# A change to a kernel

A Trainium2 kernel in Tile for eight cores. Each change is traced through the code before it is run; then its result is given, and at the end why.

## The inputs

From the reference program:

~~~python
D_MODEL = 1024
BATCH = 1
SEQ = 256
DEPTH = 1
CHUNK = 64
Q_BLOCK = 128
RWKV_WIDTH = D_MODEL // 2
RWKV_HEAD = 64
RWKV_HEADS = RWKV_WIDTH // RWKV_HEAD
DECAY_LORA = 64
AAA_LORA = 64
GATE_LORA = 128
DIFF_WIDTH = D_MODEL - RWKV_WIDTH
DIFF_HEAD = 64
DIFF_HEADS = DIFF_WIDTH // (2 * DIFF_HEAD)
MEM_LEN = 256
XATTN_HEADS = 4
XATTN_HEAD = D_MODEL // XATTN_HEADS
N_EXPERTS = 32
TOP_K = 4
D_FF = D_MODEL
SWIGLU_LIMIT = 7.0
SWIGLU_ALPHA = 1.702
MOE_BLOCK = 256
NORM_EPS = 1e-5
GN_EPS = 64e-5
RWKV_COL_SIZES = (RWKV_WIDTH, RWKV_WIDTH, RWKV_WIDTH, DECAY_LORA, AAA_LORA, GATE_LORA)
SHIFT_COLS = sum(RWKV_COL_SIZES)
IN_COLS = SHIFT_COLS + 3 * DIFF_WIDTH
kernel_name = "hybrid_rwkv7_diffattn_moe_block"
~~~

The reference program's inputs, by name, type and shape, before any split over the cores:

~~~text
x: bfloat16 [1, 256, 1024]
mem: bfloat16 [1, 256, 1024]
norm1_g: bfloat16 [1, 1024]
w_in: bfloat16 [1, 1024, 3328]
mu_shift: bfloat16 [1, 1792]
w0: bfloat16 [1, 512]
w2: bfloat16 [1, 64, 512]
a0: bfloat16 [1, 512]
a2: bfloat16 [1, 64, 512]
g2: bfloat16 [1, 128, 512]
k_k: bfloat16 [1, 512]
k_a: bfloat16 [1, 512]
r_k: bfloat16 [1, 8, 64]
lnx_g: bfloat16 [1, 512]
lnx_b: bfloat16 [1, 512]
lam_q1: bfloat16 [1, 64]
lam_k1: bfloat16 [1, 64]
lam_q2: bfloat16 [1, 64]
lam_k2: bfloat16 [1, 64]
subln_g: bfloat16 [1, 128]
w_out: bfloat16 [1, 1024, 1024]
norm2_g: bfloat16 [1, 1024]
mem_norm_g: bfloat16 [1, 1024]
wq_x: bfloat16 [1, 1024, 1024]
wkv_x: bfloat16 [1, 1024, 2048]
wo_x: bfloat16 [1, 1024, 1024]
norm3_g: bfloat16 [1, 1024]
router_w: bfloat16 [1, 1024, 32]
router_b: bfloat16 [1, 32]
moe_w1: bfloat16 [1, 32, 1024, 2048]
moe_b1: bfloat16 [1, 32, 2048]
moe_w2: bfloat16 [1, 32, 1024, 1024]
moe_b2: bfloat16 [1, 32, 1024]
final_g: bfloat16 [1024]
~~~

## The kernel

This version passes the check below. Parts that the changes do not touch are left out, as marked.

~~~python
import math
import ml_dtypes
import numpy as np
import concourse.bass as bass
from concourse import mybir
F32 = mybir.dt.float32
BF = mybir.dt.bfloat16
F16 = mybir.dt.float16
FR = mybir.dt.float32r
ACT = mybir.ActivationFunctionType
ALU = mybir.AluOpType
AX = mybir.AxisListType
G8 = [list(range(8))]
C3 = ("core_a", "core_b", "hbm")
KAP = math.exp(-0.5)
CAP = 64
def input_shard_spec():
    return {
        "w2": (None, None, C3),
        "a2": (None, None, C3),
        "g2": (None, None, C3),
        "w0": (None, C3),
# ... lines 23 to 34 left out
def const_table():
    cols, off = [], {}
    def add(name, a):
        a = np.asarray(a, np.float32)
        full = np.zeros((128, a.shape[1]), np.float32)
        full[: a.shape[0]] = a
        off[name] = (sum(c.shape[1] for c in cols), a.shape[1])
        cols.append(full)
    i = np.arange(128)
    r, c = i[:, None], i[None, :]
    same = lambda n: (r // n) == (c // n)
# ... lines 46 to 71 left out
    add("iota", np.tile(np.where(np.arange(64) < CAP, np.arange(64) + 1, -1000)[None, :], (128, 1)))
# ... lines 73 to 78 left out
def kernel(tc, ins, outs):
    nc = tc.nc
    out = outs[0]
    V, S, P, T = nc.vector, nc.scalar, nc.gpsimd, nc.tensor
# ... lines 83 to 90 left out
    idram = nc.inline_tensor(np.concatenate([eye, dup], 1).astype(np.float16), name="itab")
    nsp = coff["split"]
    with (
        tc.tile_pool(name="keep", bufs=1) as kp,
        tc.tile_pool(name="w", bufs=4) as wp,
        tc.tile_pool(name="psA", bufs=5, space=bass.MemoryType.PSUM) as psA,
        tc.tile_pool(name="psB", bufs=3, space=bass.MemoryType.PSUM) as psB,
    ):
        def pa(shape=(128, 512), dt=F32, name="pa"):
            return psA.tile(list(shape), dt, name=name, tag="pa")
        def pb(shape=(128, 512), dt=F32, name="pb"):
            return psB.tile(list(shape), dt, name=name, tag="pb")
        kp0 = kp
        cstB = kp.tile([128, ctab.shape[1] - nsp], BF, name="cstB")
        def C(name, p0=0, p1=128):
            o, w = coff[name]
            return cstA[p0:p1, o : o + w] if o < nsp else cstB[p0:p1, o - nsp : o - nsp + w]
        pool_p1 = tc.tile_pool(name="p1", bufs=1)
        p1 = pool_p1.__enter__()
        cstA = p1.tile([128, nsp], BF, name="cstA")
        lda, ldp = nc.scalar.dma_start, nc.gpsimd.dma_start
        chain = []
        def gate(d, src):
            tc.add_manual_dep(
                d.ins, src.ins.name,
                mybir.DependencyInfo(mybir.DependencyClass.Sync, mybir.DependencyReason.DATA), reason="issue order",
            )
        def ld(depth=4, /, **kw):
            d = nc.sync.dma_start(**kw)
            if len(chain) >= depth:
                gate(d, chain[-depth])
            chain.append(d)
            return d
        lds = nc.sync.dma_start
        onef = kp.tile([128, 128], F32, name="onef")
        V.memset(onef[:], 1.0)
        warm = kp.tile([1, 1], F32, name="warm")
        V.memset(warm[:], 0.0)
        S.activation(warm[:], warm[:], ACT.Exp)
        xt = kp.tile([128, 2, 1024], BF, name="xt")
        x = ins["x"]
        itab = kp.tile([128, 256], F16, name="itab_s")
        i16 = itab[:, 0:128]
        g1b = p1.tile([128, 1024], BF, name="g1b", tag="gain")
# ... lines 135 to 139 left out
        wA = p1.tile([128, 8, 832], BF, name="wA")
        pid2 = pid_sp // 2
        def ldw(dst, n, src, depth=4):
            ld(depth, out=wA[:, :, dst : dst + n], in_=win[:, :, bass.ds(src, n)])
# ... lines 144 to 148 left out
        lora = p1.tile([128, 2, 64], BF, name="lora")
        colb = kp.tile([128, 12], BF, name="colb")
        colc = kp.tile([128, 2], BF, name="colc")
# ... lines 152 to 169 left out
        g2w = p1.tile([128, 64], BF, name="g2w")
        ldp(out=colc[:, 0:1], in_=col(mu[1664:1792]))
        ldp(out=g2w[:], in_=ins["g2"][0])
        lamt = p1.tile([128, 4, 64], BF, name="lamt")
# ... lines 174 to 177 left out
        pool_pm = tc.tile_pool(name="pm", bufs=1, side="right")
        pm = pool_pm.__enter__()
        memt = pm.tile([128, 2, 1024], BF, name="memt")
        ld(out=memt[:], in_=ins["mem"][0].rearrange("(b p) f -> p b f", p=128))
        gmb = pm.tile([128, 1024], BF, name="gmb")
        ld(out=gmb[:], in_=ins["mem_norm_g"][0:1, :].partition_broadcast(128)[:, 0, :])
        wkv = ins["wkv_x"][0].rearrange("(k p) f -> p k f", p=128)
        wk = pm.tile([128, 8, 256], BF, name="wk")
        wv = pm.tile([128, 8, 256], BF, name="wv")
        ld(out=wk[:], in_=wkv[:, :, bass.ds(pid2 * 256, 256)])
        ld(out=wv[:], in_=wkv[:, :, bass.ds(pid2 * 256 + 1024, 256)])
        wout = p1.tile([128, 1024], BF, name="wout")
        ld(out=wout[0:64, :], in_=ins["w_out"][0, bass.ds(pid_sp * 64, 64), :])
        ld(out=wout[64:128, :], in_=ins["w_out"][0, bass.ds(pid_sp * 64 + 512, 64), :])
        wo = pm.tile([128, 2, 512], BF, name="wo")
        ld(out=wo[:], in_=ins["wo_x"][0].rearrange("(k p) f -> p k f", p=128))
        wq = kp.tile([128, 8, 256], BF, name="wq")
        ld(out=wq[:], in_=ins["wq_x"][0].rearrange("(k p) f -> p k f", p=128))
        g4 = pm.tile([4, 3, 256], BF, name="g4")
        for i, v in enumerate([ins["norm2_g"][0], ins["norm3_g"][0], ins["final_g"][:]]):
            lds(out=g4[:, i, :], in_=v.rearrange("(j f) -> j f", j=4))
        rw = kp.tile([128, 8, 32], BF, name="rw")
        lds(out=rw[:], in_=ins["router_w"][0].rearrange("(k p) f -> p k f", p=128))
        rbb = kp.tile([128, 32], BF, name="rbb")
        lds(out=rbb[:], in_=ins["router_b"][0:1, :].partition_broadcast(128)[:, 0, :])
        b1t = kp.tile([4, 2048], BF, name="b1t")
        lds(out=b1t[:], in_=ins["moe_b1"][0])
        b2t = kp.tile([32, 1024], BF, name="b2t")
# ... lines 206 to 208 left out
        def unit_tile(pool, key, tag):
            e, kind = key
            wunits[key] = pool.tile([128, 8, 1024], BF, name=f"wu{e}{kind}", tag=tag)
        def load_pieces(key, qs):
            e, kind = key
            t = wunits[key]
            src = {"g": w1d[e, :, 0:1024], "l": w1d[e, :, 1024:2048], "w": w2d[e]}[kind]
            src = src.rearrange("(k p) f -> p k f", p=128)
            for q in qs:
                if kind == "w":
                    ks, cs = slice(2 * (q % 4), 2 * (q % 4) + 2), slice(512 * (q // 4), 512 * (q // 4) + 512)
                else:
                    ks, cs = slice(q, q + 1), slice(0, 1024)
                ld(4, out=t[:, ks, cs], in_=src[:, ks, cs])
        def load_unit(pool, key, tag):
            unit_tile(pool, key, tag)
            load_pieces(key, range(8))
# ... lines 226 to 232 left out
        def rsqrt(out, xin, n, eps=None, floor=None):
            rsn[0] += 1
            nm = f"rq{rsn[0]}"
            ta = kp.tile([128, n], F32, name=nm + "a")
            tb = kp.tile([128, n], F32, name=nm + "b")
            tp = kp.tile([128, n], F32, name=nm + "p")
            tx = kp.tile([128, n], F32, name=nm + "x")
# ... lines 240 to 258 left out
        def bc3(ap, n):
            return ap.rearrange("p (o f) -> p o f", o=1).to_broadcast([128, n, 128])
        def stats_T(src, gain, dst, off, nm, mul, p1, after=None):
            ss = p1.tile([128, 2], F32, name=nm + "ss")
            rs = p1.tile([128, 2], F32, name=nm + "rs")
            dg = p1.tile([128, 2, 128], F32, name=nm + "dg", tag="dg")
            xgs = []
            for b in range(2):
                xg = p1.tile([128, 1024], F16, name=nm + f"xg{b}", tag=f"xg{b}")
                mul.tensor_tensor(xg[:], src[:, b, :], gain[:], op=ALU.mult)
                xgs.append(xg)
            for b in range(2):
                xg = xgs[b]
                sq = p1.tile([128, 1024], BF, name=nm + "sq", tag="nsq")
# ... lines 273 to 285 left out
            def bcast():
                ps = pb((128, 256), name=nm + "rb")
                T.matmul(ps[:], lhsT=onef[:], rhs=dg[:].rearrange("p a t -> p (a t)"), start=True, stop=True)
                return ps
            return rs, bcast
        xT1 = p1.tile([128, 8, 257], F16, name="xT1")
        V.memset(xT1[:, :, 0:1], 0.0)
        xrs, xrb = stats_T(xt, g1b, xT1, 1, "x", V, p1)
        def proj2m(c0s, name):
            ps = pa((128, len(c0s), 129), name=name)
            for i, c0 in enumerate(c0s):
                for k in range(8):
                    for h in range(2):
                        T.matmul(
                            ps[64 * h : 64 * h + 64, i, :], lhsT=wA[:, k, c0 : c0 + 64],
                            rhs=xT1[:, k, 128 * h : 128 * h + 129],
                            start=(k == 0), stop=(k == 7), tile_position=(0, 64 * h), skip_group_check=True,
                        )
            return ps
        def proj2e(ps, name):
            n = ps.shape[1]
            t = p1.tile([128, n, 129], F32, name=name + "t")
            V.tensor_tensor(
                t[:], ps[:], rsH[:].rearrange("p (o f) -> p o f", o=1).to_broadcast([128, n, 129]), op=ALU.mult
            )
            return t
        def shift(t, i, m, name):
            a = p1.tile([128, 128], F32, name=name + "a", tag="sha", bufs=2)
            o = p1.tile([128, 128], F16, name=name)
            S.activation(a[:], t[:, i, 1:129], ACT.Copy, scale=omu[:, m : m + 1])
            V.scalar_tensor_tensor(o[:], t[:, i, 0:128], cf[:, m : m + 1], a[:], op0=ALU.mult, op1=ALU.add)
            return o
# ... lines 318 to 325 left out
        rsF = p1.tile([128, 257], F32, name="rsF")
        V.memset(rsF[:, 0:1], 0.0)
        rsH = p1.tile([128, 129], F32, name="rsH")
# ... lines 329 to 331 left out
        cf = kp.tile([128, 12], F32, name="cf")
        V.tensor_copy(cf[:], pdup[:])
        omu = kp.tile([128, 5], F32, name="omu")
        V.tensor_scalar(omu[:], cf[:, 0:5], -1.0, 1.0, op0=ALU.mult, op1=ALU.add)
        half = kp.tile([128, 2], F32, name="half")
        V.tensor_scalar(half[:], cf[:, 5:7], 0.5, None, op0=ALU.mult)
        omka = kp.tile([128, 1], F32, name="omka")
        V.tensor_scalar(omka[:], cf[:, 8:9], -1.0, 1.0, op0=ALU.mult, op1=ALU.add)
        blk = kp.tile([128, 2], FR, name="blk")
# ... lines 341 to 343 left out
        sqk = p1.tile([128, 128], FR, name="sqk")
# ... lines 345 to 348 left out
        thw = p1.tile([128, 128], F16, name="thw")
# ... lines 350 to 360 left out
        inv = p1.tile([128, 2], F32, name="inv")
        rsqrt(inv[:], pss[:], 2, floor=1e-24)
        dgk = p1.tile([128, 2, 128], F32, name="dgk", tag="dg")
# ... lines 364 to 374 left out
        sg = p1.tile([128, 2, 128], F32, name="sg")
# ... lines 376 to 379 left out
        sc = p1.tile([128, 2, 128], F32, name="sc")
        V.tensor_tensor_scan(sc[:, 0, :], C("reset"), sig, 0.0, op0=ALU.mult, op1=ALU.add)
        V.tensor_tensor(sc[:, 1, :], sc[:, 0, :], sig, op=ALU.subtract)
        ep = p1.tile([128, 2, 128], F32, name="ep")
        en = p1.tile([128, 128], F32, name="en")
        S.activation(en[:], sc[:, 0, :], ACT.Exp, scale=KAP)
        S.activation(ep[:], sc[:], ACT.Exp, scale=-KAP)
        k2 = p1.tile([128, 128], F32, name="k2")
        V.tensor_scalar(k2[:], a_, cf[:, 8:9], omka[:], op0=ALU.mult, op1=ALU.add)
        V.tensor_tensor(k2[:], k2[:], k_[:], op=ALU.mult)
        KR = p1.tile([128, 2, 128], FR, name="KR")
        Kh = p1.tile([128, 128], FR, name="Kh")
        V.tensor_tensor(Kh[:], k2[:], en[:], op=ALU.mult)
        V.tensor_tensor(KR[:, 1, :], r_[:], ep[:, 0, :], op=ALU.mult)
        kap = p1.tile([128, 128], F32, name="kap")
        V.scalar_tensor_tensor(kap[:], k_[:], cf[:, 7:8], pinv[:], op0=ALU.mult, op1=ALU.mult)
        V.tensor_tensor(KR[:, 0, :], kap[:], ep[:, 1, :], op=ALU.mult)
        bb = p1.tile([128, 128], F32, name="bb")
        V.tensor_tensor(bb[:], kap[:], a_, op=ALU.mult)
        Bh = p1.tile([128, 128], FR, name="Bh")
        V.tensor_tensor(Bh[:], bb[:], en[:], op=ALU.mult)
        F4 = p1.tile([128, 3, 128], F16, name="F4")
# ... lines 402 to 406 left out
        gm = p1.tile([128, 2, 4, 128], F16, name="gm")
        N_ = p1.tile([128, 2, 2, 128], F16, name="N1", tag="NN", bufs=2)
        B1 = p1.tile([128, 2, 128], F16, name="B1")
        B2 = p1.tile([128, 2, 128], F16, name="B2")
# ... lines 411 to 426 left out
        Tc = p1.tile([128, 2, 2, 128], F16, name="T1", tag="TT", bufs=2)
        fl3 = lambda t: t[:].rearrange("p a b t -> p (a b) t")
        V.tensor_tensor(fl3(Tc), fl3(N_), bc3(i16, 4), op=ALU.add)
# ... lines 430 to 442 left out
        tk = p1.tile([128, 4, 2, 64], F16, name="tk")
        S.copy(tk[:].rearrange("p q j t -> p q (j t)"), ptk[:])
        tz = p1.tile([128, 2, 2, 64], F16, name="tz")
# ... lines 446 to 448 left out
        RH = p1.tile([128, 2, 2, 64], F16, name="RH")
# ... lines 450 to 454 left out
        def l2(t, a):
            return t[:, a].rearrange("p b t -> p (b t)")
        for lev in range(3):
# ... lines 458 to 462 left out
            Nn = p1.tile([128, 2, 2, 128], F16, name=f"N{2 << lev}", tag="NN", bufs=2)
            V.tensor_copy(Nn[:, 0], pu[:])
            S.copy(Nn[:, 1], pl[:])
            N_ = Nn
# ... lines 467 to 472 left out
            Tn = p1.tile([128, 2, 2, 128], F16, name=f"T{2 << lev}", tag="TT", bufs=2)
# ... lines 474 to 476 left out
        for lev, Bm in enumerate((B1, B2)):
# ... lines 478 to 480 left out
            Pm = p1.tile([128, 2, 128], F16, name=f"Pm{lev}")
            V.tensor_scalar(Pm[:, 0, :], pp[:, 0, :], -1.0, None, op0=ALU.mult)
            S.activation(Pm[:, 1, :], pp[:, 1, :], ACT.Copy, scale=-1.0)
            Tn = p1.tile([128, 2, 2, 128], F16, name=f"Tm{lev}", tag="TT", bufs=2)
# ... lines 485 to 501 left out
        nWG = p1.tile([128, 2, 2, 64], F16, name="nWG")
# ... lines 503 to 509 left out
        CT = {}
# ... lines 511 to 517 left out
        ctt = p1.tile([128, 64], F16, name="ctt")
        H = [None] * 4
        for c in range(3):
# ... lines 521 to 540 left out
            Hn = p1.tile([128, 64], F16, name=f"H{c + 1}")
            V.tensor_copy(Hn[o, :], ph[o, :])
            H[c + 1] = Hn[o, :]
        QT = p1.tile([128, 128], F16, name="QT")
        V.tensor_tensor(QT[:], pq[:], KR[:, 1, :], op=ALU.add)
        rkb = p1.tile([128, 128], FR, name="rkb")
# ... lines 547 to 549 left out
        bon = p1.tile([128, 2], F32, name="bon")
        V.tensor_copy(bon[:], pbon[:])
        bvt = p1.tile([128, 2, 64], F16, name="bvt")
# ... lines 553 to 559 left out
        qz = p1.tile([128, 2, 256], F16, name="qz")
        V.memset(qz[0:64, 1, :], 0.0)
        V.memset(qz[64:128, 0, :], 0.0)
        kd = p1.tile([128, 256], F16, name="kd")
        def proj(c0, m, name):
            ps = pb((128, 256), name=name)
            for k in range(8):
                T.matmul(ps[0:m, :], lhsT=wA[:, k, c0 : c0 + m], rhs=xT1[:, k, 1:257], start=(k == 0), stop=(k == 7))
            return ps
# ... lines 569 to 573 left out
        gdt = p1.tile([128, 257], F32, name="gdt")
        V.tensor_tensor(gdt[:], pgd[:], rsF[:], op=ALU.mult)
        gdm = kp.tile([128, 2], F32, name="gdm")
        gate(V.tensor_copy(gdm[:, 0:1], colc[:, 0:1]), plw_i)
        gate(V.tensor_scalar(gdm[:, 1:2], colc[:, 0:1], -1.0, 1.0, op0=ALU.mult, op1=ALU.add), plw_i)
        sln = kp.tile([128, 1], F32, name="sln")
        gate(V.tensor_scalar(sln[64:128, :], colc[64:128, 1:2], 0.8, None, op0=ALU.mult), gram_inst)
        gda = p1.tile([128, 256], F32, name="gda")
        P.tensor_scalar(gda[:], gdt[:, 1:257], gdm[:, 1:2], None, op0=ALU.mult)
        V.scalar_tensor_tensor(gda[:], gdt[:, 0:256], gdm[:, 0:1], gda[:], op0=ALU.mult, op1=ALU.add)
        sgd = p1.tile([128, 256], F16, name="sgd")
# ... lines 585 to 588 left out
        gg = p1.tile([64, 256], F32, name="gg")
        S.copy(gg[:], pgg[0:64, :])
        yT = p1.tile([128, 256], F16, name="yT")
        mv = p1.tile([128, 2, 2], F32, name="mv")
        pys = []
        for j in range(2):
# ... lines 595 to 606 left out
            st = p1.tile([128, 6], F32, name=f"st{j}")
            V.bn_stats(st[:], py[:])
            V.bn_aggr(mv[:, j, :], st[:])
        rsy = p1.tile([128, 2], F32, name="rsy")
        rsqrt(rsy[:], mv[:, :, 1], 2, eps=64e-5)
        pyT = pa((64, 2, 256), F16, name="pyT")
        for j in range(2):
            yn = p1.tile([128, 64], F16, name=f"yn{j}")
# ... lines 615 to 617 left out
        o1 = p1.tile([64, 256], F32, name="o1")
# ... lines 619 to 621 left out
        vd = p1.tile([128, 2, 128], F16, name="vd")
# ... lines 623 to 631 left out
        lp = p1.tile([128, 2, 64], F32, name="lp")
        lv = lamt[:].rearrange("p (a b) f -> p a b f", b=2)
        gate(V.tensor_tensor(lp[:], lv[:, :, 0, :], lv[:, :, 1, :], op=ALU.mult), gram_inst)
        ls = p1.tile([128, 2], F32, name="ls")
        V.tensor_reduce(ls[:], lp[:], axis=AX.X, op=ALU.add)
        S.activation(ls[:], ls[:], ACT.Exp)
        nlam = p1.tile([128, 1], F32, name="nlam")
# ... lines 639 to 641 left out
        dsc = p1.tile([128, 2, 2], F32, name="dsc")
        V.tensor_scalar(dsc[:, 0, :], xrs[:], 0.125, None, op0=ALU.mult)
        V.tensor_scalar(dsc[:, 1, :], xrs[:], -0.125, None, op0=ALU.mult)
        oss = p1.tile([128, 2], F32, name="oss")
        ors = p1.tile([128, 2], F32, name="ors")
        ods, pscs = [], []
        pidh_v = pid_v % 2
        for i in range(2):
            nk = 128 * (i + 1)
            psc = pb((128, 2, 256), name="psc")
            for c in range(2):
                if i == 1:
                    T.matmul(
                        psc[:, c, 0:128], lhsT=qz[:, c, 128:256], rhs=kd[:, 0:128],
                        start=True, stop=True, skip_group_check=True,
                    )
                T.matmul(
                    psc[:, c, nk - 128 : nk], lhsT=qz[:, c, 128 * i : 128 * i + 128], rhs=kd[:, nk - 128 : nk],
                    start=True, stop=False, skip_group_check=True,
                )
                T.matmul(
                    psc[:, c, nk - 128 : nk], lhsT=um[0:1, 0:128], rhs=um[0:1, 128:256],
                    start=False, stop=True, skip_group_check=True,
                )
            pscs.append(psc)
        for i in range(2):
            nk = 128 * (i + 1)
            psc = pscs[i]
            mx = p1.tile([128, 2], F32, name=f"mx{i}")
            V.tensor_reduce(mx[:], psc[:, :, 0:nk], axis=AX.X, op=ALU.max)
            V.tensor_scalar(mx[:], mx[:], dsc[:, 1, i : i + 1], None, op0=ALU.mult)
            pe = p1.tile([128, 2, 256], F16, name=f"pe{i}")
            sm = p1.tile([128, 2], F32, name=f"sm{i}")
            for c in range(2):
                S.activation(
                    pe[:, c, 0:nk], psc[:, c, 0:nk], ACT.Exp, bias=mx[:, c : c + 1], scale=dsc[:, 0, i : i + 1],
                    accum_out=sm[:, c : c + 1],
                )
            V.reciprocal(sm[:], sm[:])
            V.tensor_tensor(sm[:, 1:2], sm[:, 1:2], nlam[:], op=ALU.mult)
            at = p1.tile([128, 256], F16, name=f"at{i}")
# ... lines 683 to 685 left out
            )
            pat = pb((128, 256), F16, name="pat")
            for kt in range(i + 1):
                T.transpose(pat[:, 128 * kt : 128 * kt + 128], at[:, 128 * kt : 128 * kt + 128], i16)
            aT = p1.tile([128, 256], F16, name=f"aT{i}")
            S.copy(aT[:, 0:nk], pat[:, 0:nk])
            po = pb((128, 128), name="po")
            for kt in range(i + 1):
                T.matmul(
                    po[:], lhsT=aT[:, 128 * kt : 128 * kt + 128], rhs=vd[:, kt, :], start=(kt == 0), stop=(kt == i)
                )
            od = p1.tile([128, 128], F32, name=f"od{i}")
            V.tensor_copy(od[:], po[:])
            osq = p1.tile([128, 128], F16, name=f"osq{i}")
            S.activation(osq[:], po[:], ACT.Square, scale=128.0**-0.5, accum_out=oss[:, i : i + 1])
            ods.append(od)
        rsqrt(ors[:], oss[:], 2, eps=1e-5)
        pot = pb((128, 256), F16, name="pot")
        for i in range(2):
            on = p1.tile([128, 64], F16, name=f"on{i}")
            V.tensor_scalar(on[:], ods[i][:, bass.ds(pidh_v * 64, 64)], ors[:, i : i + 1], None, op0=ALU.mult)
            T.transpose(pot[64:128, 128 * i : 128 * i + 128], on[:], i16)
        V.tensor_scalar(yT[64:128, :], pot[64:128, :], sln[64:128, :], None, op0=ALU.mult)
        own = kp.tile([128, 1], F32, name="own")
        oo = coff["own"][0]
        gate(V.tensor_copy(own[:], cstB[:, bass.ds(pid_v + oo - nsp, 1)]), kd_inst)
        sx = kp.tile([128, 2, 32], BF, name="sx")
        for b in range(2):
            V.tensor_scalar(sx[:, b, :], C(f"sum{b}"), own[:], None, op0=ALU.mult)
        s1 = kp.tile([128, 2, 1024], F16, name="s1")
        for b in range(2):
            for hf in range(2):
# ... lines 718 to 721 left out
                )
                (S.copy if hf else V.tensor_copy)(s1[:, b, 512 * hf : 512 * hf + 512], ps[:])
                out_i = oi
        gj = kp0.tile([128, 3, 256], BF, name="gj")
        for i in range(3):
            ps = pb((128, 256), name="pgj")
            gate(T.matmul(ps[:], lhsT=C("jrep", 0, 4), rhs=g4[:, i, :], start=True, stop=True), out_i)
            S.copy(gj[:, i, :], ps[:])
        memT = pm.tile([128, 8, 256], F16, name="memT")
        mrs, mrb = stats_T(memt, gmb, memT, 0, "m", P, pm, out_i)
        rsM = pm.tile([128, 256], F32, name="rsM")
        S.copy(rsM[:], mrb()[:])
        pool_p1.__exit__(None, None, None)
        h2 = kp.tile([128, 256], F32, name="h2")
        r3 = kp.tile([128, 8, 256], F16, name="r3")
        lg = kp.tile([128, 33], F32, name="lg")
        P.memset(lg[:], 0.0)
        lgr = kp.tile([128, 8, 33], F32, name="lgr")
        pool_w2 = tc.tile_pool(name="w2p", bufs=3, reuse_waits="tile")
        wp2 = pool_w2.__enter__()
        pool_p2 = tc.tile_pool(name="p2", bufs=1, reuse_waits="tile")
        kp = pool_p2.__enter__()
        r1 = kp.tile([128, 2, 1024], F16, name="r1")
        def alltoall(dst, src):
            fl = lambda t: (t if isinstance(t, bass.AP) else t[:]).rearrange("p b f -> p (b f)")
            with tc.collective(replica_groups=G8, shared_outs=[fl(dst)], sems=1) as cc:
                (recv,) = cc.sems
                inc = cc.remote_dma_broadcast_einops(
                    fl(dst), fl(src), remote_sem=recv, rearrange="R (S p) f -> S (R p) f"
                )
                cc.wait_inc(recv, inc, acquire=[fl(dst)])
                return cc.last_trigger
# ... lines 754 to 756 left out
        def row_rs(hsrc, nm):
            sq = p2.tile([128, 256], BF, name=nm + "sq")
            ssf = p2.tile([128, 1], F32, name=nm + "ss")
            S.activation(sq[:], hsrc[:], ACT.Square, accum_out=ssf[:])
            return rs_from(ssf, nm)
        def rs_from(ssf, nm):
            rs = p2.tile([128, 1], F32, name=nm + "rs")
            ps = pa((128, 1), name=nm + "ps")
            T.matmul(ps[:], lhsT=bjf[:], rhs=ssf[:], start=True, stop=True)
            rsqrt(rs[:], ps[:], 1, eps=1e-5)
            return rs
        bjf = kp0.tile([128, 128], F32, name="bjf")
        P.tensor_copy(bjf[:], C("bj"))
        def warm_pe(n, after, w=512):
            pw_ = pb((128, 512), name="pwarm")
            for i in range(n):
                m = T.matmul(pw_[:, 0:w], lhsT=i16, rhs=wunits[(0, "g")][:, 0, 0:w], start=True, stop=True)
                if i == 0:
                    gate(m, after)
        ph1_i = [None]
        def sum4(recv, pieces, extra=()):
            ps = pa((128, 256), name="psum4")
            for n, rh in enumerate(extra):
                T.matmul(ps[:], lhsT=i16, rhs=rh, start=(n == 0), stop=False, skip_group_check=True)
            for j in range(4):
                o = ps[32 * j : 32 * j + 32, :]
                mm = [(lh, rh) for lh, rh in pieces(j)]
                for n, (lh, rh) in enumerate(mm):
                    ph1_i[0] = T.matmul(o, lhsT=lh, rhs=rh, start=(n == 0 and not extra), stop=(n == len(mm) - 1), tile_position=(0, 32 * j), skip_group_check=True)
            return ps
        ph1 = sum4(
            r1,
            lambda j: [(sx[:, b, :], xt[:, b, 256 * j : 256 * j + 256]) for b in range(2)]
            + [(C(f"sum{b}"), r1[:, b, 256 * j : 256 * j + 256]) for b in range(2)],
        )
        h1n = kp.tile([128, 256], F16, name="h1n")
        V.tensor_tensor(h1n[:], ph1[:], gj[:, 0, :], op=ALU.mult)
        h1 = kp.tile([128, 256], F32, name="h1")
        S.copy(h1[:], ph1[:])
        def rowT(src, nm):
            ps = pa((128, 2, 128), F16, name=nm + "p")
            for k in range(2):
                T.transpose(ps[:, k, :], src[:, 128 * k : 128 * k + 128], i16)
            t = kp.tile([128, 2, 128], F16, name=nm)
            V.tensor_copy(t[:], ps[:])
            return t
        hT = rowT(h1n, "hT")
        HT = kp.tile([128, 8, 2, 4, 32], F16, name="HT")
        htf = HT[:].rearrange("p r k j t -> p r (k j t)")
        rs2 = row_rs(h1, "n2")
        rsx = kp.tile([128, 8, 1], F32, name="rsx")
# ... lines 808 to 818 left out
        kmT = kp0.tile([128, 2, 256], F16, name="kmT")
        vmT = pm.tile([128, 2, 256], F16, name="vmT")
        def mem_kv():
            for wt, dst in ((wk, kmT), (wv, vmT)):
                for d in range(2):
                    ps = pb((128, 256), name="pkv")
                    for k in range(8):
                        ki = T.matmul(
                            ps[:], lhsT=wt[:, k, 128 * d : 128 * d + 128], rhs=memT[:, k, :], start=(k == 0), stop=(k == 7)
                        )
                        if k == 0:
                            gate(ki, ph1_i[0])
                    if dst is kmT:
                        V.tensor_tensor(dst[:, d, :], ps[:], rsM[:], op=ALU.mult)
                    else:
                        S.copy(dst[:, d, :], ps[:])
        mem_kv()
        vp = kp0.tile([128, 2, 512], F16, name="vp")
        for kt in range(2):
            ps = pb((128, 512), name="pvp")
            for d in range(2):
                T.matmul(
# ... lines 841 to 844 left out
        pool_w3 = tc.tile_pool(name="w3", bufs=2, side="right", reuse_waits="tile")
        wp3 = pool_w3.__enter__()
        rsq_ = kp.tile([128, 2, 2], F32, name="rsq_")
        V.tensor_scalar(rsq_[:, 0, :], rsx[:, 0:2, 0], 0.0625, None, op0=ALU.mult)
        V.tensor_scalar(rsq_[:, 1, :], rsx[:, 0:2, 0], -0.0625, None, op0=ALU.mult)
        qT = kp.tile([128, 2, 256], F16, name="qT")
        for d in range(2):
            ps = pa((128, 256), name="pqx")
            for k in range(8):
# ... lines 854 to 858 left out
                )
            (S.copy if d else V.tensor_copy)(qT[:, d, :], ps[:])
        xm = kp.tile([128, 2], F32, name="xm")
        xe = kp.tile([128, 2, 256], F16, name="xe")
        xsum = kp.tile([128, 2], F32, name="xsum")
        xT = kp.tile([128, 2, 2, 128], F16, name="xT")
        s2 = kp.tile([128, 2, 512], F16, name="s2")
        r2 = kp.tile([128, 2, 512], F16, name="r2")
        pxss = []
        for b in range(2):
            pxs = pa((128, 256), name=f"pxs{b}")
            for d in range(2):
                px_i = T.matmul(
                    pxs[:], lhsT=qT[:, d, 128 * b : 128 * b + 128], rhs=kmT[:, d, :], start=(d == 0), stop=(d == 1)
                )
            pxss.append(pxs)
        warm_pe(10, px_i, 128)
        for b in range(2):
            bs = slice(b, b + 1)
            V.tensor_reduce(xm[:, bs], pxss[b][:], axis=AX.X, op=ALU.max)
            V.tensor_tensor(xm[:, bs], xm[:, bs], rsq_[:, 1, bs], op=ALU.mult)
            S.activation(
                xe[:, b, :], pxss[b][:], ACT.Exp, bias=xm[:, bs], scale=rsq_[:, 0, bs], accum_out=xsum[:, bs]
            )
            pxt = pb((128, 2, 128), F16, name="pxt")
            for kt in range(2):
                T.transpose(pxt[:, kt, :], xe[:, b, 128 * kt : 128 * kt + 128], i16)
            V.tensor_copy(xT[:, b], pxt[:])
            V.reciprocal(xsum[:, bs], xsum[:, bs])
# ... lines 888 to 897 left out
        h1h = kp.tile([128, 256], F16, name="h1h")
        P.tensor_copy(h1h[:], h1[:])
        h1l = kp.tile([128, 256], F16, name="h1l")
# ... lines 901 to 906 left out
        h2g = kp.tile([128, 256], F16, name="h2g")
        V.tensor_tensor(h2g[:], ph2[:], gj[:, 1, :], op=ALU.mult)
        rs3 = row_rs(ph2, "n3")
        xT3 = rowT(h2g, "xT3")
        S.copy(h2[:], ph2[:])
        rows = "R (i p) f -> S (R p) i f"
        plg = pb((128, 32), name="plg")
        R = slice(0, 32)
        for k in range(8):
# ... lines 916 to 925 left out
        mo = kp.tile([32, 8], F32, name="mo")
        V.max(mo[:], lg[R, 0:32])
        nmo = kp.tile([32, 1], F32, name="nmo")
        V.tensor_scalar(nmo[:], mo[:, 0:1], -1.0, None, op0=ALU.mult)
        ego = kp.tile([32, 32], F32, name="ego")
        S.activation(ego[:], lg[R, 0:32], ACT.Exp, bias=nmo[:])
        gso = kp.tile([32, 1], F32, name="gso")
        V.scalar_tensor_tensor(
            ego[:], lg[R, 0:32], mo[:, 3:4], ego[:], op0=ALU.is_ge, op1=ALU.mult, accum_out=gso[:]
        )
        V.reciprocal(gso[:], gso[:])
        g16 = kp.tile([32, 32], F16, name="g16")
        V.tensor_scalar(g16[:], ego[:], gso[:], None, op0=ALU.mult)
        pgo = pb((32, 32), F16, name="pgo")
        T.transpose(pgo[:], g16[:], itab[0:32, 0:32])
        gT = kp0.tile([32, 32], F16, name="gT")
        V.tensor_copy(gT[:], pgo[:])
        pool_p2.__exit__(None, None, None)
        kp = kp0
        with tc.tile_pool(name="m", bufs=1, reuse_waits="tile") as mp:
            p2 = kp = mp
# ... lines 947 to 954 left out
            def bias(es, kind):
                co = 0 if kind == "g" else 1024
                tl = [pa((128, 512), name="phh") for _ in range(2)]
                for hf in range(2):
                    for ei, e in enumerate(es):
                        T.matmul(
                            tl[hf][64 * ei : 64 * ei + 64, :], lhsT=e4[:, e, :],
                            rhs=b1t[:, co + 512 * hf : co + 512 * hf + 512],
                            start=True, stop=False, skip_group_check=True, tile_position=(0, 64 * ei),
                        )
                return tl
            tl0 = [bias((0, 1), kind) for kind in ("g", "l")]
            m8 = mp.tile([128, 2, 8], F32, name="m8")
# ... lines 968 to 970 left out
            mk = mp.tile([128, 2, 4], BF, name="mk")
            V.tensor_tensor(mk[:], lo, m8[:, :, 3:4].to_broadcast([128, 2, 4]), op=ALU.is_ge)
            ppos = pb((128, 2, 4), name="ppos")
            T.matmul(ppos[:, 0, :], lhsT=C("triu"), rhs=mk[:, 0, :], start=True, stop=True, skip_group_check=True)
            T.matmul(ppos[:, 1, :], lhsT=C("triu"), rhs=mk[:, 1, :], start=True, stop=False, skip_group_check=True)
            T.matmul(ppos[:, 1, :], lhsT=C("ones"), rhs=mk[:, 0, :], start=False, stop=True, skip_group_check=True)
            cnt = mp.tile([128, 1], mybir.dt.int32, name="cnt")
            posm = mp.tile([128, 8], F32, name="posm")
# ... lines 979 to 984 left out
            sel01 = mp.tile([128, 8, 64], BF, name="sel01")
            sel = mp.tile([128, 8, 64], F16, name="sel")
            def make_sel(pos):
                V.tensor_tensor(
                    sel01[:],
                    iota.rearrange("p (o f) -> p o f", o=1).to_broadcast([128, 8, 64]),
                    pos[:].rearrange("p (e o) -> p e o", o=1).to_broadcast([128, 8, 64]),
                    op=ALU.is_equal,
                )
                for b in range(2):
                    V.tensor_scalar(
                        sel[:, 4 * b : 4 * b + 4, :], sel01[:, 4 * b : 4 * b + 4, :], lgr[:, b, 32:33], None, op0=ALU.mult
                    )
            make_sel(posm)
            xg = mp.tile([128, 8, 256], F16, name="xg")
            sel2 = sel[:].rearrange("p (b e) f -> p b (e f)", b=2)
            def gather():
                for q in range(4):
                    ps = pb((128, 2, 256), name="pxg")
                    for bk in range(2):
                        for b in range(2):
                            T.matmul(
                                ps[:, bk, :], lhsT=r3[:, 2 * q + b, 128 * bk : 128 * bk + 128], rhs=sel2[:, b, :],
                                start=(b == 0), stop=(b == 1),
                            )
                    (S.copy if q % 2 else V.tensor_copy)(xg[:, 2 * q : 2 * q + 2, :], ps[:])
            gather()
            eo = mp.tile([128, 2, 8], F32, name="eo")
            nm8 = mp.tile([128, 2], F32, name="nm8")
            V.tensor_scalar(nm8[:], m8[:, :, 0], -1.0, None, op0=ALU.mult)
            gs = mp.tile([128, 2], F32, name="gs")
            lof = mp.tile([128, 2, 4], F32, name="lof")
            V.tensor_copy(lof[:], lo)
            for b in range(2):
                S.activation(eo[:, b, 0:4], lof[:, b, :], ACT.Exp, bias=nm8[:, b : b + 1])
                S.activation(eo[:, b, 4:8], m8[:, b, 0:4], ACT.Exp, bias=nm8[:, b : b + 1], accum_out=gs[:, b : b + 1])
            V.reciprocal(gs[:], gs[:])
            gl = mp.tile([128, 2, 4], F32, name="gl")
# ... lines 1023 to 1026 left out
            gsel = mp.tile([128, 8, 64], F16, name="gsel")
            h2h = kmT[:, 0, :]
            glh = mp.tile([128, 2, 4], F32, name="glh")
            V.tensor_scalar(glh[:], gl[:], 0.5, None, op0=ALU.mult)
            def make_gsel():
                P.tensor_tensor(
                    gsel[:], sel01[:],
                    glh[:].rearrange("p b (e o) -> p (b e) o", o=1).to_broadcast([128, 8, 64]), op=ALU.mult,
                )
            make_gsel()
            gate(P.tensor_copy(h2h, h2[:]), cnt_i)
            gsT = mp.tile([128, 2, 2, 128], F16, name="gsT")
            def slots_T(dst):
                pgs = pb((128, 2, 2, 128), F16, name="pgs")
                gsf = gsel[:].rearrange("p (b r e) f -> p b r (e f)", b=2, r=2)
                for pr in range(2):
                    for b in range(2):
                        T.transpose(pgs[:, pr, b, :], gsf[:, b, pr, :], i16)
                S.copy(dst, pgs[:])
            h16 = lambda ap: ap.bitcast(F16).rearrange("p (b f) -> p b f", b=2)
            sA = [h16(xt[:, hf, :]) for hf in range(2)]
            rA = [h16(wq[:, 4 * hf : 4 * hf + 4, :].rearrange("p a f -> p (a f)")) for hf in range(2)]
            sq4 = onef[:].bitcast(BF)
            ss4 = mp.tile([128, 1], F32, name="ss4")
            ph3 = psB.tile([128, 256], F32, name="ph3", tag="pb")
            def up(es, kind, wt, load=None, tl=None):
                if load is not None:
                    load(kind)
                tl = bias(es, kind) if tl is None else tl
                for k in range(8):
                    for hf in range(2):
                        for ei, e in enumerate(es):
                            T.matmul(
                                tl[hf][64 * ei : 64 * ei + 64, :], lhsT=xg[:, k, 64 * e : 64 * e + 64],
                                rhs=wt(e, kind)[:, k, 512 * hf : 512 * hf + 512],
                                start=False, stop=(k == 7), skip_group_check=True, tile_position=(0, 64 * ei),
                            )
                return tl
            def swish(tl, ths=None):
                r = []
                for hf in range(2):
                    gmn = mp.tile([128, 512], F32, name="gmn", tag="gmn", bufs=2)
                    V.tensor_scalar(gmn[:], tl[hf][:], 7.0, None, op0=ALU.min)
                    th = mp.tile([128, 512], F32, name="th", tag="th", bufs=2)[:] if ths is None else ths[hf]
                    S.activation(th, gmn[:], ACT.Tanh, scale=0.851)
                    V.scalar_tensor_tensor(th, th, 1.0, gmn[:], op0=ALU.add, op1=ALU.mult)
                    r.append(th)
                return r
            def gated(th, tl, acs=None):
                r = []
                for hf in range(2):
                    ln = mp.tile([128, 512], F32, name="ln", tag="ln", bufs=1)
                    V.tensor_scalar(ln[:], tl[hf][:], 7.0, -7.0, op0=ALU.min, op1=ALU.max)
                    ac = mp.tile([128, 512], F16, name="ac", tag="ac", bufs=2)[:] if acs is None else acs[hf]
                    V.scalar_tensor_tensor(ac, ln[:], 1.0, th[hf], op0=ALU.add, op1=ALU.mult)
                    r.append(ac)
                return r
            def act_T(acs, aT):
                for hf in range(2):
                    pt = pb((128, 4, 128), F16, name="pact")
                    for k in range(4):
                        T.transpose(pt[:, k, :], acs[hf][:, 128 * k : 128 * k + 128], i16)
                    S.copy(aT[:, 4 * hf : 4 * hf + 4, :], pt[:])
            aTs = [mp.tile([128, 8, 128], F16, name=f"aT_{i}") for i in range(2)]
            wu = lambda e, kind: wunits[(e, kind)]
            act_T(gated(swish(up((0, 1), "g", wu, tl=tl0[0])), up((0, 1), "l", wu, tl=tl0[1])), aTs[0])
            slots_T(gsT[:])
            th1 = swish(up((2, 3), "g", wu))
            ac1 = gated(th1, up((2, 3), "l", wu))
            def layer2(es, aT, y, hf, wt):
                cs = slice(512 * hf, 512 * hf + 512)
                ps = pa((128, 512), name="pyy")
                for k in range(8):
                    for ei, e in enumerate(es):
                        T.matmul(
                            ps[64 * ei : 64 * ei + 64, :], lhsT=aT[:, k, 64 * ei : 64 * ei + 64],
                            rhs=wt(e)[:, k, cs],
                            start=(k == 0), stop=(k == 7), skip_group_check=True, tile_position=(0, 64 * ei),
                        )
                S.copy(y[:, 512 * hf : 512 * hf + 256], ps[:, 0:256])
                V.tensor_copy(y[:, 512 * hf + 256 : 512 * hf + 512], ps[:, 256:512])
            ys = [vp[:].rearrange("p a f -> p (a f)"), mp.tile([128, 1024], F16, name="y1")[:]]
            for pr in range(2):
                es = (2 * pr, 2 * pr + 1)
                aT = aTs[pr]
                y = ys[pr]
                if pr == 1:
                    act_T(ac1, aTs[1])
                for hf in range(2):
                    cs = slice(512 * hf, 512 * hf + 512)
                    layer2(es, aT, y, hf, lambda e: wunits[(e, "w")])
                    if pr == 0:
                        continue
                    for b in range(2):
                        ps = pa((128, 512), name="pcb")
                        for q in range(2):
                            T.matmul(ps[:], lhsT=gsT[:, q, b, :], rhs=ys[q][:, cs], start=(q == 0), stop=(q == 1))
                        (S.copy if b else V.tensor_copy)(sA[hf][:, b, :], ps[:])
            with tc.If(big > CAP):
                wbuf = [wp2.tile([128, 8, 1024], BF, name=f"wx{i}", tag="wu2") for i in range(2)]
                def wx(e, kind):
                    src = {"g": w1d[e, :, 0:1024], "l": w1d[e, :, 1024:2048], "w": w2d[e]}[kind]
                    nc.sync.dma_start(out=wbuf[e % 2][:], in_=src.rearrange("(k p) f -> p k f", p=128))
                scr = wp2.tile([128, 8, 1024], BF, name="wx2", tag="wu2")
# ... lines 1131 to 1158 left out
            flat = lambda t: t.rearrange("p b f -> p (b f)")
            with tc.collective(replica_groups=G8, shared_outs=[flat(t) for t in rA], sems=2) as cc:
                incs = [
                    cc.remote_dma_broadcast_einops(
                        flat(rA[hf]), flat(sA[hf]), remote_sem=cc.sems[hf], rearrange="R (S p) f -> S (R p) f"
                    )
                    for hf in range(2)
                ]
                for hf in range(2):
                    cc.wait_inc(cc.sems[hf], incs[hf], acquire=[flat(rA[hf])])
            for hf in range(2):
                js = slice(64 * hf, 64 * hf + 64)
                for j in (2 * hf, 2 * hf + 1):
                    o = ph3[32 * j : 32 * j + 32, :]
                    kw = dict(tile_position=(0, 32 * j), skip_group_check=True)
                    T.matmul(o, lhsT=itab[:, 32 * j : 32 * j + 32], rhs=h2h, start=True, stop=False, **kw)
                    T.matmul(o, lhsT=gT[:], rhs=b2t[:, 256 * j : 256 * j + 256], start=False, stop=False, **kw)
                    for b in range(2):
                        T.matmul(
                            o, lhsT=C(f"sum{b}"), rhs=rA[hf][:, b, 256 * (j % 2) : 256 * (j % 2) + 256],
                            start=False, stop=(b == 1), **kw,
                        )
                S.activation(sq4[js, :], ph3[js, :], ACT.Square, accum_out=ss4[js, :])
            rs4 = rs_from(ss4, "n4")
            fin = mp.tile([128, 256], BF, name="fin")
            V.scalar_tensor_tensor(fin[:], ph3[:], rs4[:], gj[:, 2, :], op0=ALU.mult, op1=ALU.mult)
            r4 = s1[:].rearrange("p b (c f) -> p (b c) f", c=4).bitcast(BF)
            with tc.collective(replica_groups=G8, shared_outs=[r4], sems=1) as cc:
                (recv,) = cc.sems
                inc = cc.remote_dma_broadcast_einops(
                    r4, fin[:], remote_sem=recv, repeat="R (i p) f -> S (R p) i f", sizes={"p": 16}
                )
                cc.wait_inc(recv, inc, acquire=[r4])
# ... lines 1192 to 1200 left out
~~~

## The check

Each version is built for the chip and then run in the instruction-level simulator with its race detector on. The run must end, and the outputs must be finite and agree with the reference within bounds. A version can fail by a data race, a semaphore race, a deadlock, NaN or inf, wrong values, a read of memory that it has not written, or a refusal by the build. The simulator fills memory that was never written with NaN and refuses most reads of bytes that still belong to an earlier tile. Tile gives a tile its slot at its first write; tiles of one tag take their slots in the order in which the code first writes them, while other ready work may be reordered; a deadlock over slots is found when the kernel is built. The race detector takes semaphore waits and drains, with what follows from them, as order. Queue order serves between TensorE's matmuls and transposes, except in the row-tile case below; on another engine it does not order a compute instruction's write after an earlier compute instruction's read, whatever the distance. It also counts as data races, when nothing orders them, two engines on one PSUM bank and 32-partition quadrant, reads included; two matmuls from different row tiles of one tiling mode into one bank and quadrant; and two Pool instructions in which different Q7 cores both read or both write the same 16 partitions, the cores being counted from each operand's start partition. A wait on an engine's compute instruction covers its earlier compute instructions. Most reads of SBUF or PSUM bytes last written under another tensor's name are refused, padding included.

## Change 1, to the kernel above

~~~diff
--- before.py
+++ after.py
@@ -934,12 +934,8 @@
             ego[:], lg[R, 0:32], mo[:, 3:4], ego[:], op0=ALU.is_ge, op1=ALU.mult, accum_out=gso[:]
         )
         V.reciprocal(gso[:], gso[:])
-        g16 = kp.tile([32, 32], F16, name="g16")
+        g16 = kp0.tile([32, 32], F16, name="g16")
         V.tensor_scalar(g16[:], ego[:], gso[:], None, op0=ALU.mult)
-        pgo = pb((32, 32), F16, name="pgo")
-        T.transpose(pgo[:], g16[:], itab[0:32, 0:32])
-        gT = kp0.tile([32, 32], F16, name="gT")
-        V.tensor_copy(gT[:], pgo[:])
         pool_p2.__exit__(None, None, None)
         kp = kp0
         with tc.tile_pool(name="m", bufs=1, reuse_waits="tile") as mp:
@@ -1048,7 +1044,6 @@
             rA = [h16(wq[:, 4 * hf : 4 * hf + 4, :].rearrange("p a f -> p (a f)")) for hf in range(2)]
             sq4 = onef[:].bitcast(BF)
             ss4 = mp.tile([128, 1], F32, name="ss4")
-            ph3 = psB.tile([128, 256], F32, name="ph3", tag="pb")
             def up(es, kind, wt, load=None, tl=None):
                 if load is not None:
                     load(kind)
@@ -1091,6 +1086,19 @@
             wu = lambda e, kind: wunits[(e, kind)]
             act_T(gated(swish(up((0, 1), "g", wu, tl=tl0[0])), up((0, 1), "l", wu, tl=tl0[1])), aTs[0])
             slots_T(gsT[:])
+            pgo = pb((32, 32), F16, name="pgo")
+            T.transpose(pgo[:], g16[:], itab[0:32, 0:32])
+            gT = kp0.tile([32, 32], F16, name="gT")
+            V.tensor_copy(gT[:], pgo[:])
+            phb = pb((128, 256), name="phb")
+            T.matmul(phb[:], lhsT=i16, rhs=h2h, start=True, stop=False, skip_group_check=True)
+            for j in range(4):
+                T.matmul(
+                    phb[32 * j : 32 * j + 32, :], lhsT=gT[:], rhs=b2t[:, 256 * j : 256 * j + 256],
+                    start=False, stop=True, tile_position=(0, 32 * j), skip_group_check=True,
+                )
+            hb = kmT[:, 1, :]
+            S.copy(hb, phb[:])
             th1 = swish(up((2, 3), "g", wu))
             ac1 = gated(th1, up((2, 3), "l", wu))
             def layer2(es, aT, y, hf, wt):
@@ -1166,22 +1174,27 @@
                 ]
                 for hf in range(2):
                     cc.wait_inc(cc.sems[hf], incs[hf], acquire=[flat(rA[hf])])
+            ph3 = [pb((128, 256), name=f"ph3{hf}") for hf in range(2)]
+            for hf in range(2):
+                T.matmul(
+                    ph3[hf][64 * hf : 64 * hf + 64, :], lhsT=itab[:, 64 * hf : 64 * hf + 64], rhs=hb, start=True, stop=False,
+                    tile_position=(0, 64 * hf), skip_group_check=True,
+                )
             for hf in range(2):
                 js = slice(64 * hf, 64 * hf + 64)
-                for j in (2 * hf, 2 * hf + 1):
-                    o = ph3[32 * j : 32 * j + 32, :]
-                    kw = dict(tile_position=(0, 32 * j), skip_group_check=True)
-                    T.matmul(o, lhsT=itab[:, 32 * j : 32 * j + 32], rhs=h2h, start=True, stop=False, **kw)
-                    T.matmul(o, lhsT=gT[:], rhs=b2t[:, 256 * j : 256 * j + 256], start=False, stop=False, **kw)
-                    for b in range(2):
+                for b in range(2):
+                    for j in (2 * hf, 2 * hf + 1):
                         T.matmul(
-                            o, lhsT=C(f"sum{b}"), rhs=rA[hf][:, b, 256 * (j % 2) : 256 * (j % 2) + 256],
-                            start=False, stop=(b == 1), **kw,
+                            ph3[hf][32 * j : 32 * j + 32, :], lhsT=C(f"sum{b}"),
+                            rhs=rA[hf][:, b, 256 * (j % 2) : 256 * (j % 2) + 256],
+                            start=False, stop=(b == 1), tile_position=(0, 32 * j), skip_group_check=True,
                         )
-                S.activation(sq4[js, :], ph3[js, :], ACT.Square, accum_out=ss4[js, :])
+                S.activation(sq4[js, :], ph3[hf][js, :], ACT.Square, accum_out=ss4[js, :])
             rs4 = rs_from(ss4, "n4")
             fin = mp.tile([128, 256], BF, name="fin")
-            V.scalar_tensor_tensor(fin[:], ph3[:], rs4[:], gj[:, 2, :], op0=ALU.mult, op1=ALU.mult)
+            for hf in range(2):
+                js = slice(64 * hf, 64 * hf + 64)
+                V.scalar_tensor_tensor(fin[js, :], ph3[hf][js, :], rs4[js, :], gj[js, 2, :], op0=ALU.mult, op1=ALU.mult)
             r4 = s1[:].rearrange("p b (c f) -> p (b c) f", c=4).bitcast(BF)
             with tc.collective(replica_groups=G8, shared_outs=[r4], sems=1) as cc:
                 (recv,) = cc.sems
~~~

### Trace

1. The diff in order.
 - Hunk 1: `g16` moves from the p2 pool to `kp0`; `pgo`, its transpose, `gT` and its copy leave this place.
 - Hunk 2: the single `ph3` tile on tag "pb" is dropped.
 - Hunk 3: after `slots_T`, `pgo` and `gT` return. A new `phb` (tag "pb", 128x256 F32) takes one full matmul and four column-tile matmuls. `S.copy` stores it in `hb = kmT[:, 1, :]`.
 - Hunk 4: two "pb" tiles `ph3[0]`, `ph3[1]`, each seeded by a 64-column matmul of `hb`; the `sum{b}` matmuls loop b outside j. Activation and `fin` go by halves.

2. `g16` lifetime. `V.tensor_scalar(g16[:], ego[:], gso[:], ...)` still runs before `pool_p2.__exit__`, so `ego` and `gso` are read inside their own pool. The later reader is `T.transpose(pgo[:], g16[:], ...)`, inside pool m. Could pool m reuse those bytes? With `kp0` being the keep pool, open to the end, it cannot. The cost is 64 B per partition, so no space sum is needed. `gT` comes from `kp0` as before, only later.

3. Transpose operands. `g16` is [32,32] F16, the identity `itab[0:32, 0:32]` is F16, and `pgo` is F16. The output is 32 elements per row from an aligned start, an even count, so the pairwise write of a 2-byte transpose that the Trainium skill's PSUM page describes puts each at its own address. `V.tensor_copy(gT[:], pgo[:])` reads exactly the 32 partitions and 32 columns written.

4. `phb` accumulation. The first matmul has `lhsT=i16` (128x128), `rhs=h2h` (128x256) and `start=True`. It clears the bits of the bank over all four quadrants and sets columns 0..255, leaving phb = h2h. For j=0, rows 0..31 receive gT.T @ b2t[:, 0:256]; j=1 takes rows 32..63 and columns 256..511; j=3 takes rows 96..127 and columns 768..1023. All have `start=False`, and the bits are set, so they add. The removed code added the same b2t slice into the same rows 32j. K is 32 on partitions 0..31 for both `gT` and `b2t`, M is 32, and the output starts at 32j, which matches `(0, 32 * j)`.

5. Do two row tiles meet in that bank? The four small matmuls all have row position 0, and the first uses all rows, in another tiling mode. No two distinct row tiles of one mode write there, and matmuls complete in program order according to the Trainium skill's TensorE page. The neighbours are `slots_T` before and `bias((2,3),"g")` after; they write other tiles, and all live tiles have different banks.

6. Who owns `kmT[:, 1, :]`? It is written by `mem_kv` with d=1 and read by the `pxs` matmuls with `rhs=kmT[:, d, :]`. Those precede the second `alltoall` and the router. The ACT write of `hb` comes after them in code and addresses the same tile, so the tracked write-after-read gives a wait on TensorE. That wait is also implied: phb needs h2h, which descends from `ph2`. Does the new write clash with `h2h`? `kmT[:, 0, :]` is F16 elements 0..255 and `hb` is 256..511, which are disjoint. `h2h` is written by Pool before the matmul reads it, under the same tile name. No printed later line reads the old kmT content. The If body is partly left out and the diff leaves it unchanged; it is not judged.

7. Slots of tag "pb", bufs=3. Around the insertion the first writes run: two `pact`, `pgs`, `pgo`, `phb`, then two `pact` for `ac1`. `pgs` is freed by `S.copy(dst, pgs[:])`, `pgo` by the V copy and `phb` by the S copy. Could `phb` hold its slot for something behind it? Its inputs are `h2h` (Pool, gated on `cnt_i`), `gT` (V, from `pgo`), and `i16` and `b2t` (loads). None needs a later "pb" tile. The following `up` tiles use tag "pa". No cycle forms.

8. The two `ph3` tiles. Their first writes follow the If block and both are open together: two of three slots. Nothing printed between them and `fin` asks for "pb"; `rs_from` uses `pa`. The old `ph3` was likewise first written only at this place, so dropping the early `tile()` call frees no slot earlier.

9. Seeding by hand. For hf=0, `itab[:, 0:64]` gives out[m] = hb[m] in rows 0..63. For hf=1, `itab[:, 64:128]` gives hb[64+m] in rows 64..127 at `(0, 64)`. Since itab is `[eye, dup]`, columns 0..127 are the identity. Each seed starts its own bank and sets bits on its two quadrants. Then hf=0: b=0,j=0; b=0,j=1; b=1,j=0; b=1,j=1, with rhs columns 0..255 and 256..511. For hf=1, j=2,3 give j%2 = 0,1, the same columns of `rA[1]`. Every add finds set bits, and no second `start` touches a bank. K is 128 throughout, so there is one row position.

10. Halves not written: `ph3[0]` rows 64..127 and `ph3[1]` rows 0..63 stay unwritten. Are they read? `S.activation` reads `ph3[hf][js, :]` and the fin operation reads `ph3[hf][js, :]`, with js 0..63 for hf=0 and 64..127 for hf=1. Each read lies inside its seed. `fin` is complete after both halves, as are `ss4` and `sq4`.

11. Bank conflicts. ACT reads bank ph3[0] while TensorE may write ph3[1]: the banks differ. V reads ph3[hf] only after `rs4`, whose matmul takes `ss4[:]` and thus both activations. So ACT and V cannot overlap on either bank. The new `hb` copy on ACT follows the last `phb` matmul by dependency, and no other engine reads `phb`.

12. Operand legality of `fin`: in0 is PSUM F32; in1 `gj[js, 2, :]` and the scalar `rs4[js, :]` are SBUF, both starting at partition 0 or 64. One PSUM tensor and one SBUF tensor means no pair of SBUF tensor inputs in different quadrants.

13. Semaphores and the collective. The `recv` semaphores, increments and acquires are unchanged. The seeds do not read rA; if scheduled before the wait, they touch only `itab`, `hb` and PSUM. The rA readers are still tile reads behind `acquire`.

14. Values. The sum h2 + bias is now rounded once more to F16 before the expert sums are added. h2h was F16 already, so the added error is of the same size, about 2^-11 relative, below the BF rounding of `fin`. All terms appear once: h2h and bias in hb, the two expert sums afterwards.

15. Weighing. The riskiest new access is the ACT write of `kmT[:, 1, :]`. It is closed by the chain from the `pxs` reads through `ph2` and `h2h` to `phb`, and by the disjoint element range. The half-written ph3 banks are closed by the `js` slices. No fault remains on the printed lines; the residue is a left-out line that might use the second half of kmT. The forecast is a pass.

Verdict before the run: it passes the check (chance of passing: 85 in 100).

### Result

The version passed the check.

## Why change 1 passed

A near version deadlocked:

~~~text
concourse.bass_interp.DeadlockException: Deadlock detected!
Tile pxg_1726 (needed by I-1705, BassTileConditionalBlock from kernel.py::1131) is waiting for a slot of tag 'pb' of pool 'psB' (bufs=3); only 1 of that tag's slots is held (by ph3_1394), but this control-flow block can't start until as many are free as its body uses.
If the tiles on a line above must be live at the same time, raise bufs= for their tag or give some of them another tag.
Core 0, ins I-2070, InstRemoteDMABroadcastHostgenTriggerAnt from kernel.py::1168 deadlocked waiting for instruction I-2055, InstTensorTensor from kernel.py::1164 to complete in instruction I-2070
[cut]
~~~

From that version to this one (the hunks that bear on the fault; one other is left out):

~~~diff
--- before.py
+++ after.py
@@ -1092,4 +1091,13 @@
             gT = kp0.tile([32, 32], F16, name="gT")
             V.tensor_copy(gT[:], pgo[:])
+            phb = pb((128, 256), name="phb")
+            T.matmul(phb[:], lhsT=i16, rhs=h2h, start=True, stop=False, skip_group_check=True)
+            for j in range(4):
+                T.matmul(
+                    phb[32 * j : 32 * j + 32, :], lhsT=gT[:], rhs=b2t[:, 256 * j : 256 * j + 256],
+                    start=False, stop=True, tile_position=(0, 32 * j), skip_group_check=True,
+                )
+            hb = kmT[:, 1, :]
+            S.copy(hb, phb[:])
             th1 = swish(up((2, 3), "g", wu))
             ac1 = gated(th1, up((2, 3), "l", wu))
@@ -1113,10 +1121,4 @@
                 if pr == 1:
                     act_T(ac1, aTs[1])
-                    T.matmul(ph3[:], lhsT=i16, rhs=h2h, start=True, stop=False, skip_group_check=True)
-                    for j in range(4):
-                        T.matmul(
-                            ph3[32 * j : 32 * j + 32, :], lhsT=gT[:], rhs=b2t[:, 256 * j : 256 * j + 256],
-                            start=False, stop=False, tile_position=(0, 32 * j), skip_group_check=True,
-                        )
                 for hf in range(2):
                     cs = slice(512 * hf, 512 * hf + 512)
@@ -1173,18 +1175,25 @@
                 for hf in range(2):
                     cc.wait_inc(cc.sems[hf], incs[hf], acquire=[flat(rA[hf])])
+            ph3 = [pb((128, 256), name=f"ph3{hf}") for hf in range(2)]
+            for hf in range(2):
+                T.matmul(
+                    ph3[hf][64 * hf : 64 * hf + 64, :], lhsT=itab[:, 64 * hf : 64 * hf + 64], rhs=hb, start=True, stop=False,
+                    tile_position=(0, 64 * hf), skip_group_check=True,
+                )
             for hf in range(2):
                 js = slice(64 * hf, 64 * hf + 64)
-                for j in (2 * hf, 2 * hf + 1):
-                    o = ph3[32 * j : 32 * j + 32, :]
-                    kw = dict(tile_position=(0, 32 * j), skip_group_check=True)
-                    for b in range(2):
+                for b in range(2):
+                    for j in (2 * hf, 2 * hf + 1):
                         T.matmul(
-                            o, lhsT=C(f"sum{b}"), rhs=rA[hf][:, b, 256 * (j % 2) : 256 * (j % 2) + 256],
-                            start=False, stop=(b == 1), **kw,
+                            ph3[hf][32 * j : 32 * j + 32, :], lhsT=C(f"sum{b}"),
+                            rhs=rA[hf][:, b, 256 * (j % 2) : 256 * (j % 2) + 256],
+                            start=False, stop=(b == 1), tile_position=(0, 32 * j), skip_group_check=True,
                         )
-                S.activation(sq4[js, :], ph3[js, :], ACT.Square, accum_out=ss4[js, :])
+                S.activation(sq4[js, :], ph3[hf][js, :], ACT.Square, accum_out=ss4[js, :])
             rs4 = rs_from(ss4, "n4")
             fin = mp.tile([128, 256], BF, name="fin")
-            V.scalar_tensor_tensor(fin[:], ph3[:], rs4[:], gj[:, 2, :], op0=ALU.mult, op1=ALU.mult)
+            for hf in range(2):
+                js = slice(64 * hf, 64 * hf + 64)
+                V.scalar_tensor_tensor(fin[js, :], ph3[hf][js, :], rs4[js, :], gj[js, 2, :], op0=ALU.mult, op1=ALU.mult)
             r4 = s1[:].rearrange("p b (c f) -> p (b c) f", c=4).bitcast(BF)
             with tc.collective(replica_groups=G8, shared_outs=[r4], sems=1) as cc:
~~~

The place where this could most easily have broken is PSUM tag "pb" at `with tc.If(big > CAP)`. The rule comes from the message: the block "can't start until as many are free as its body uses". With `bufs=3` and one slot held, two were free and still too few, so the body needs all three.

The near version wrote `ph3` under `pr == 1`, before the If. Its last reader is the `fin` operation, after the If. `ph3_1394` therefore kept a slot that the block needed, and the block had to finish before `fin` could free it. The instruction ids at the end of the message are likely downstream symptoms.

Here that early sum goes to `phb`, and `S.copy(hb, phb[:])` moves it to SBUF and ends the tile before the If. `ph3 = [pb((128, 256), name=f"ph3{hf}") ...]` gets its first writes only after the block, from the `hb` seeds, so nothing on "pb" spans it.

The kernel before the change had the early `psB.tile` call too. What protected it was its first write after the If, since Tile gives the slot at the first write.

Sums stay right: `phb` and each of the two `ph3` banks are started once, all later matmuls into them use `start=False`, and every read of `ph3` is limited to `js`.

The trace in hindsight. The forecast was right. Steps 7 and 8 decided it only in part. Step 7 frees `phb` through the S copy, and step 8 says the first writes "follow the If block". Neither counts what the block itself demands, three free "pb" slots, so the closest risk was closed by a fact whose weight was not stated. The body lines are left out; the number follows from the message, not from the print.

Step 6 set the left-out If lines aside, and step 15 kept an unseen use of the second half of `kmT` as a doubt. The pass settles that for the check: no access there broke the run or its values. It settles nothing for a chip, which is not run.

To carry over. When a PSUM accumulation is started earlier so that its tile would live across a `tc.If`, count the tag's slots left free against what the block's body uses; a partial sum copied to SBUF before the block and seeded into a new tile after it holds none.
